# A change to a kernel

A Trainium2 kernel in Tile. Each change is traced through the code before it is run; then its result is given, and at the end why.

## The inputs

From the reference program:

~~~python
D_MODEL = 1024
BATCH = 1
SEQ = 128
DEPTH = 2
DEC_BATCH = 1
DEC_SEQ = 256
PAST_LEN = 128
GRID_W = 64
N_EVEN = (DEPTH + 1) // 2
N_ODD = DEPTH // 2
MLA_HEADS = 8
Q_LORA = 384
KV_LORA = 256
QK_NOPE = 64
QK_ROPE = 32
V_HEAD = 64
CONV_CH = 512
CONV_W = 31
CONV_PAD = CONV_W // 2
GQA_HEADS = 16
GQA_KV_HEADS = 4
GQA_HEAD_DIM = 64
D_FF = 2816
MACARON = 0.5
N_MOD = 9
Q_BLOCK = 128
ROPE_BASE = 10000.0
EPS = 1e-6
IN_A = Q_LORA + KV_LORA + QK_ROPE + 2 * CONV_CH
MIX_A = MLA_HEADS * V_HEAD + CONV_CH
IN_C = (GQA_HEADS + 2 * GQA_KV_HEADS) * GQA_HEAD_DIM
MIX_C = GQA_HEADS * GQA_HEAD_DIM
kernel_name = 'hybrid_mla_conformer_gqa_diffusion_step'
~~~

The reference program's inputs, by name, type and shape:

~~~text
x_prompt: float32 [1, 128, 1024]
x_sample: float32 [1, 256, 1024]
cache_mla_ckv: float32 [1, 1, 128, 256]
cache_mla_krope: float32 [1, 1, 128, 32]
cache_gqa_k: float32 [1, 1, 128, 4, 64]
cache_gqa_v: float32 [1, 1, 128, 4, 64]
c: float32 [1, 1024]
c_ctx: float32 [1024]
g_ff1: float32 [2, 1024]
w_ff1_in: float32 [2, 1024, 5632]
w_ff1_out: float32 [2, 2816, 1024]
g_mix: float32 [2, 1024]
g_ff2: float32 [2, 1024]
w_ff2_in: float32 [2, 1024, 5632]
w_ff2_out: float32 [2, 2816, 1024]
w_mod: float32 [2, 1024, 9216]
b_mod: float32 [2, 9216]
w_in_a: float32 [1, 1024, 1696]
g_q_lora: float32 [1, 384]
w_q_up: float32 [1, 384, 768]
g_kv_lora: float32 [1, 256]
w_kv_up: float32 [1, 256, 1024]
w_dw: float32 [1, 31, 512]
b_dw: float32 [1, 512]
g_conv_ln: float32 [1, 512]
b_conv_ln: float32 [1, 512]
w_out_a: float32 [1, 1024, 1024]
w_in_c: float32 [1, 1024, 1536]
g_q_head: float32 [1, 64]
g_k_head: float32 [1, 64]
w_out_c: float32 [1, 1024, 1024]
g_final: float32 [1024]
~~~

## The kernel

This version passes the check below. Parts that the changes do not touch are left out, as marked.

~~~python
from collections import deque
import concourse.bass as bass
import concourse.tile as tile
from concourse import mybir
F32 = mybir.dt.float32
F32R = mybir.dt.float32r
BF16 = mybir.dt.bfloat16
I32 = mybir.dt.int32
AF = mybir.ActivationFunctionType
ALU = mybir.AluOpType
AX = mybir.AxisListType
PSUM = bass.MemoryType.PSUM
P = 128
D = 1024
ND = D // P
DFF = 2816
NF = DFF // P
NH = NF // 2
T = 384
TL = 256
TC = T - TL
TB = T + 2
UN = 2048
EPS = 1e-6
NRAW = 3
NRAWM = 2
BG1 = 4
BG2 = 8
PN = 2
NPC = 1
EV = 0
PB = (4, 2, 2)
ORD = (0, 1, 2, 3, 4, 5, 6)
FPOS = (4, 3, 2, 1)
NP_A = 0
NP_FFN = 512
NP_MIX = 1024
SEG = ((0, TL, 0), (TL, T, 1))
# ... lines 39 to 46 stand in the diff
class Step:
# ... lines 48 to 58 stand in the diff
    def run(self):
        nc, tc, a = self.nc, self.tc, self.a
        with tc.tile_pool(name="const", bufs=1) as const, \
                tc.tile_pool(name="raw", bufs=NRAW) as rawp, \
                tc.tile_pool(name="split", bufs=2) as splitp, \
                tc.tile_pool(name="tmp", bufs=2) as tmp, \
                tc.tile_pool(name="pmm", bufs=PB[0], space=PSUM) as pmm, \
                tc.tile_pool(name="ptr", bufs=PB[1], space=PSUM) as ptr, \
                tc.tile_pool(name="pax", bufs=PB[2], space=PSUM) as pax:
            self.const, self.rawp, self.splitp, self.tmp = const, rawp, splitp, tmp
            self.pmm, self.ptr, self.pax = pmm, ptr, pax
            self.body()
    def ps_mm(self):
        return self.pmm.tile([P, 512], F32, tag="mm", name="ps_mm")
    def ps_tr(self):
        return self.ptr.tile([P, 512], F32, tag="tr", name="ps_tr")
    def ps_ax(self):
        return self.pax.tile([P, 512], F32, tag="ax", name="ps_ax")
    def tb(self, tag, cols=T, bufs=None, dt=F32):
        return self.tmp.tile([P, cols], dt, tag=tag, name=tag, bufs=bufs)
    def setup(self):
        nc, a, const = self.nc, self.a, self.const
        c = lambda shape, name, dt=F32: const.tile(shape, dt, tag=name, name=name)
        self.vec = c([P, NV], "vec")
        self.cst = c([P, NK], "cst")
        self.X = c([P, ND, T], "X")
        self.Hh = c([P, ND, TB], "Hh", F32R)
        self.Hl = c([P, ND, TB], "Hl", F32R)
        self.R = c([P, T], "R")
        self.ssq = c([P, T], "ssq")
        self.epad = c([P, ND, 32], "epad")
        nc.scalar.dma_start(out=self.vec, in_=a["vec"])
        nc.scalar.dma_start(out=self.cst, in_=a["cst"])
        nc.vector.memset(self.epad, 0.0)
        self.hsel = self.cst[:, K_HSEL:K_HSEL + 2]
        self.one = self.cst[:, K_COL:K_COL + 1]
        self.ident = self.cst[:, K_ID:K_ID + P]
        self.ones = self.cst[:, K_ONE:K_ONE + P]
        nc.scalar.activation(self.epad[:, :, 0:2],
                             self.vec[:, V_C:V_C + 2 * ND].rearrange("p (k c) -> p k c", c=2), AF.Silu)
    def load_e(self):
        self.eb = self.ffnp.tile([P, 2, D], F32, tag="eb", name="eb")
        self.nc.scalar.dma_start(out=self.eb, in_=self.a["cc"].unsqueeze(0).to_broadcast([P, 2, D]))
        self.nc.scalar.activation(self.eb, self.eb, AF.Silu)
# ... lines 103 to 109 stand in the diff
            units = rings[r]
            while loaded[r] < min(n, len(units)):
                s = units[loaded[r]]
                pool = self.rawp if r == "raw" else self.ffnp
# ... lines 114 to 122 stand in the diff
            s.lo = self.splitp.tile([P, UN], F32R, tag="lo", name="wlo")
            n = s.cols
            self.nc.scalar.copy(s.hi[:, :n], s.raw[:, :n])
            m = n - self.npool * n // UN
            for eng, c0, c1 in ((self.nc.gpsimd, m, n), (self.nc.vector, 0, m)):
                if c1 > c0:
                    eng.tensor_tensor(out=s.lo[:, c0:c1], in0=s.raw[:, c0:c1],
                                      in1=s.hi[:, c0:c1].bitcast(F32), op=ALU.subtract)
            done_split.add(id(s))
        consumed = set()
        def retire():
# ... lines 134 to 140 stand in the diff
            for x in steps[i:]:
                if x.ap is not None and x.split:
                    if id(x) not in done_split:
                        if x.raw is None:
                            break
                        split(x)
                        consumed.add(id(x))
                        retire()
                    want += 1
                    if want == 2:
                        break
            if prev is not None and prev.post:
                prev.post()
            if s.mm:
                s.mm(s)
            while self.mid:
# ... lines 157 to 163 stand in the diff
            prev = s
        if prev is not None and prev.post:
            prev.post()
        while self.later:
            due, self.later = self.later, []
            for f in due:
                f()
    def pop_mid(self):
        if self.mid:
            self.mid.pop(0)()
    def pop_bg(self, n):
        for _ in range(n):
# ... lines 176 to 180 left out
            self.bg.insert(1, q) if len(self.bg) else self.bg.append(q)
    def mm3(self, out, hi, lo, rh, rl, start, stop):
        mm = self.nc.tensor.matmul
        mm(out, lhsT=lo, rhs=rh, start=start, stop=False)
        mm(out, lhsT=hi, rhs=rl, start=False, stop=False)
        mm(out, lhsT=hi, rhs=rh, start=False, stop=stop)
    def mod_steps(self, l, v):
        nc = self.nc
        st = {}
        def mm_u(u):
            def mm(s):
                if u == 0:
                    st["ps"] = self.ps_ax()
                ps = st["ps"]
                for kk in range(2):
                    for j in range(4):
                        nc.tensor.matmul(ps[32 * j:32 * j + 32, 0:256],
                                         lhsT=self.epad[:, 2 * u + kk, :],
                                         rhs=s.raw[:, kk * D + 256 * j:kk * D + 256 * j + 256],
                                         start=(u == 0 and kk == 0), stop=(u == 3 and kk == 1),
                                         tile_position=(0, 32 * j))
            return mm
        def post():
            sb = self.tb("g")[:, 0:256]
            nc.scalar.copy(sb, st["ps"][:, 0:256])
            def fin():
                ps = self.ps_ax()
                for h in range(2):
                    nc.tensor.matmul(ps[:, 8 * h:8 * h + 8], lhsT=sb[:, P * h:P * h + P],
                                     rhs=self.cst[:, K_MSEL:K_MSEL + 8], start=True, stop=True)
                m = self.const.tile([P, ND, 2], F32, tag=f"mod{l}_{v}", name=f"mod{l}_{v}")
                o = V_BMOD + (l * 9 + v) * ND
                b = self.vec[:, o:o + ND].rearrange("p (j h) -> p h j", h=2).unsqueeze(3)
                nc.vector.tensor_tensor(out=m.rearrange("p (j h) c -> p h j c", h=2),
                                        in0=ps[:, 0:16].rearrange("p (h j c) -> p h j c", h=2, c=2),
# ... lines 216 to 227 stand in the diff
                for d in range(2):
                    for c in range(2):
                        out = raw[:, d]
                        if c == 0:
                            out = self.ffnp.tile([P, D], BF16, tag="junk", name="junk")
                        nc.vector.scalar_tensor_tensor(out=out, in0=raw[:, d], scalar=1.0, in1=self.eb[:, c],
                                                       op0=ALU.mult, op1=ALU.mult,
                                                       accum_out=st["m"][:, 2 * u + d, c:c + 1])
            return go
        def post():
            m = st["m"]
            o = V_BMOD + (l * 9 + v) * ND
            nc.vector.tensor_tensor(out=m, in0=m, in1=self.vec[:, o:o + ND].unsqueeze(2).to_broadcast([P, ND, 2]),
                                    op=ALU.add)
            self.mod_finish(l, v, m)
        return [Step(self.a["wmt"][l, v, u], UN, False, unit(u), post if u == 3 else None, "rawm") for u in range(4)]
    def mod_finish(self, l, v, m):
        nc = self.nc
        if v in (SC1, SCM, SC2):
            g = {SC1: V_GF1, SCM: V_GMIX, SC2: V_GF2}[v] + l * ND
            nc.vector.scalar_tensor_tensor(
                out=m, in0=m, scalar=1.0,
                in1=self.vec[:, g:g + ND].unsqueeze(2).to_broadcast([P, ND, 2]),
                op0=ALU.add, op1=ALU.mult)
# ... lines 252 to 270 stand in the diff
        if d == 0:
            nc.scalar.activation(self.ssq, self.X[:, d, :], AF.Square)
        else:
            sq = self.tb("sq", 399)[:, :T]
            nc.scalar.activation(sq, self.X[:, d, :], AF.Square)
            nc.gpsimd.tensor_tensor(out=self.ssq, in0=self.ssq, in1=sq, op=ALU.add)
    def sum_r(self):
        ps = self.ps_ax()
        for t in range(3):
            self.nc.tensor.matmul(ps[:, t:t + 1], lhsT=self.ssq[:, t * P:t * P + P], rhs=self.one, start=True, stop=True)
        r = self.tb("r3", 3)
        self.rsqrt(r, ps[:, 0:3], 3, 1.0 / D)
        self.spread(self.R, r)
    def spread(self, out, r):
        ps = self.ps_ax()
        g = r.shape[1] // 3
        n = P // g
        for t in range(3):
            for i in range(g):
                kw = {"tile_position": (0, n * i)} if g > 1 else {}
                self.nc.tensor.matmul(ps[n * i:n * i + n, t * P:t * P + P],
                                      lhsT=r[:, g * t + i:g * t + i + 1].to_broadcast([P, n]), rhs=self.ident,
                                      start=True, stop=True, **kw)
        self.nc.scalar.copy(out, ps[:, :T])
    def rsqrt(self, out, src, n, scale):
        ve = self.nc.vector
        v, w = self.tb("rsv", 16)[:, :n], self.tb("rsw", 16)[:, :n]
        ve.tensor_scalar(out=v, in0=src, scalar1=scale, scalar2=EPS, op0=ALU.mult, op1=ALU.add)
        ve.tensor_scalar(out=out.bitcast(I32), in0=v.bitcast(I32), scalar1=-0.5, scalar2=float(0x5F3759DF),
                         op0=ALU.mult, op1=ALU.add)
        for _ in range(3):
            ve.tensor_tensor(out=w, in0=out, in1=out, op=ALU.mult)
            ve.scalar_tensor_tensor(out=w, in0=w, scalar=-0.5, in1=v, op0=ALU.mult, op1=ALU.mult)
            ve.scalar_tensor_tensor(out=out, in0=w, scalar=1.5, in1=out, op0=ALU.add, op1=ALU.mult)
    def resid(self, d, ps, gate, nxt):
        nc = self.nc
        for s0, s1, c in SEG:
            nc.vector.scalar_tensor_tensor(
# ... lines 309 to 315 stand in the diff
    def ffn(self, l, which, fill_in, fill_out, nxt, before=()):
        nc = self.nc
        wi, wo = self.a["wi"][l, which], self.a["wo"][l, which]
        gkey = (l, (G1, G2)[which])
# ... lines 320 to 341 stand in the diff
                    nc.vector.tensor_copy(ba, pa[:, T:TB])
                    ta = self.tb("ta")
                    nc.vector.tensor_tensor(out=ta, in0=pa[:, :T], in1=self.R, op=ALU.mult)
                    sa = self.tb("sa")
                    for s0, s1, c in SEG:
                        nc.scalar.activation(sa[:, s0:s1], ta[:, s0:s1], AF.Silu, bias=ba[:, c:c + 1])
                    bb = self.tb("bb", 2)
                    nc.vector.tensor_copy(bb, pb[:, T:TB])
                    t2 = self.tb("t2")
                    nc.vector.tensor_tensor(out=t2, in0=pb[:, :T], in1=self.R, op=ALU.mult)
                    g = self.tb("g")
                    for s0, s1, c in SEG:
                        nc.vector.scalar_tensor_tensor(
                            out=g[:, s0:s1], in0=t2[:, s0:s1], scalar=bb[:, c:c + 1], in1=sa[:, s0:s1],
# ... lines 356 to 362 stand in the diff
                        st["p"] = self.ps_mm()
                    hi = s.hi[:, :NH * P].rearrange("p (k m) -> p k m", m=P)
                    lo = s.lo[:, :NH * P].rearrange("p (k m) -> p k m", m=P)
                    for k in range(NH):
                        f = h * NH + k
                        self.mm3(st["p"][:, :T], hi[:, k], lo[:, k], Gh[:, f], Gl[:, f], f == 0, f == NF - 1)
                def post():
                    self.resid(d, st["p"], self.mods[gkey], nxt)
                return Step(wo[d, h], NH * P, True, mm, post if h else None)
            fill = deque(fill_in)
# ... lines 373 to 378 stand in the diff
            steps.extend(fill)
            fill = deque(fill_out)
            n, m = len(fill), 0
            for d in range(ND):
                st = {}
                for h in range(2):
                    steps.append(out_step(d, h, st))
                    while fill and m < (2 * d + h + 1) * n / (2 * ND - 2):
                        steps.append(fill.popleft())
                        m += 1
            steps.extend(fill)
            self.stream(steps)
    def in_unit(self, ap, posts):
        st = {}
        def mm(s):
            ps = [self.ps_mm() for _ in posts]
            st["p"] = ps
            hi = s.hi.rearrange("p (a k m) -> p a k m", a=2, m=P)
            lo = s.lo.rearrange("p (a k m) -> p a k m", a=2, m=P)
            for k in range(ND):
                for i, p in enumerate(ps):
                    self.mm3(p[:, :TB], hi[:, i, k], lo[:, i, k], self.Hh[:, k], self.Hl[:, k],
                             k == 0, k == ND - 1)
                if k == 4:
                    self.pop_mid()
        def post():
            for f, p in zip(posts, st["p"]):
                f(p)
        return Step(ap, UN, True, mm, post)
    def norm_in(self, ps, out):
        nc = self.nc
        b = self.tb("ba", 2)
        nc.vector.tensor_copy(b, ps[:, T:TB])
        t = self.tb("ta")
        nc.vector.tensor_tensor(out=t, in0=ps[:, :T], in1=self.R, op=ALU.mult)
        for s0, s1, c in SEG:
# ... lines 415 to 425 left out
    def attention(self, pool, heads, MXh, MXl, pairs):
        nc = self.nc
        S = {}
# ... lines 429 to 434 left out
                    kw = {"tile_position": (rows.start, 0)} if pairs else {}
# ... lines 436 to 439 left out
        def softmax(h):
            s0, s1 = S.pop(h)
            sc, nsc = heads[h][4], heads[h][5]
# ... lines 443 to 464 left out
        def pv(hs):
            pts = []
            for h in hs:
# ... lines 468 to 470 left out
                ta, tb = self.ps_tr(), self.ps_tr()
# ... lines 472 to 500 left out
    def out_steps(self, w, MXh, MXl, gate, nxt):
        steps = []
        def step(u):
            st = {}
            def mm(s):
                hi = s.hi.rearrange("p (a k m) -> p a k m", a=2, m=P)
                lo = s.lo.rearrange("p (a k m) -> p a k m", a=2, m=P)
                st["p"] = [self.ps_mm(), self.ps_mm()]
                for k in range(ND):
                    for i, p in enumerate(st["p"]):
                        self.mm3(p[:, :T], hi[:, i, k], lo[:, i, k], MXh[:, k], MXl[:, k], k == 0, k == ND - 1)
            def post():
                for i, p in enumerate(st["p"]):
                    self.resid(2 * u + i, p, gate(), nxt)
            return Step(w[u], UN, True, mm, post)
        return [step(u) for u in range(ND // 2)]
    def mixer_a(self, l, fill, nxt):
        nc, a, tc = self.nc, self.a, self.tc
        with tc.tile_pool(name="ma", bufs=1, reuse_waits="tile") as mp:
# ... lines 520 to 526 left out
            with tc.tile_pool(name="map", bufs=1, reuse_waits="tile") as pp:
# ... lines 528 to 541 left out
                def p_cq(i):
                    def f(ps):
# ... lines 544 to 552 left out
                        if i == 2:
                            def sums():
# ... lines 555 to 560 left out
                                sc = float(96) ** -0.5
# ... lines 562 to 567 left out
                    def f(ps):
                        self.norm_in(ps, cat[:, i, P:512])
                        sq = pp.tile([P, T], F32, tag="sqk", name="sqk", bufs=2)
                        nc.scalar.activation(sq, cat[:, i, P:512], AF.Square)
                        kvs.append(sq)
                        if i == 1:
                            self.later.append(ckv_norm)
# ... lines 575 to 598 left out
                    def f(ps):
                        b = self.tb("ba", 2)
                        nc.vector.tensor_copy(b, ps[:, T:TB])
                        t = self.tb("ta")
                        nc.vector.tensor_tensor(out=t, in0=ps[:, :T], in1=self.R, op=ALU.mult)
                        ua[j] = (t, b)
# ... lines 605 to 607 left out
                    def f(ps):
                        b = self.tb("bb", 2)
                        nc.vector.tensor_copy(b, ps[:, T:TB])
                        t = self.tb("t2")
                        nc.vector.tensor_tensor(out=t, in0=ps[:, :T], in1=self.R, op=ALU.mult)
                        g = self.tb("sa")
                        for s0, s1, c in SEG:
                            nc.scalar.activation(g[:, s0:s1], t[:, s0:s1], AF.Sigmoid, bias=b[:, c:c + 1])
                        at, ab = ua[j]
                        for (s0, s1, c), o in zip(SEG, (15, 286)):
                            nc.vector.scalar_tensor_tensor(out=ub[j][:, o:o + s1 - s0], in0=at[:, s0:s1],
                                                           scalar=ab[:, c:c + 1], in1=g[:, s0:s1],
                                                           op0=ALU.add, op1=ALU.mult)
                        taps(j)
# ... lines 622 to 642 left out
                def q_step(u):
                    st = {}
                    def mm(s):
                        hi = s.hi[:, :1536].rearrange("p (h k m) -> p h k m", h=4, m=P)
                        lo = s.lo[:, :1536].rearrange("p (h k m) -> p h k m", h=4, m=P)
                        st["p"] = []
                        for h in range(4):
                            p = self.ps_mm()
                            st["p"].append(p)
                            for k in range(3):
                                self.mm3(p[:, :T], hi[:, h, k], lo[:, h, k], cqh[:, k], cql[:, k], k == 0, k == 2)
                    def post():
                        for h, p in enumerate(st["p"]):
                            nc.vector.tensor_tensor(out=qT[4 * u + h], in0=p[:, :T], in1=ropeq[:, h % 2], op=ALU.mult)
                    return Step(a["wqu"][u], 1536, True, mm, post)
                def kv_step():
                    st = {}
                    def mm(s):
                        hi = s.hi.rearrange("p (k m) -> p k m", k=2)
# ... lines 662 to 681 left out
                def bg(s):
                    post = s.post
                    def f():
                        if post:
                            post()
                        self.pop_bg(BG1)
                    s.post = f
                    return s
                steps = [self.in_unit(w[j], [p_ua(j), p_ub(j)]) for j in range(4)]
# ... lines 691 to 693 left out
                steps = [steps[i] for i in ORD]
# ... lines 695 to 702 left out
            with tc.tile_pool(name="maa", bufs=1, reuse_waits="tile") as ap:
# ... lines 704 to 750 left out
    def mixer_c(self, l, fill, nxt):
        nc, a, tc = self.nc, self.a, self.tc
        with tc.tile_pool(name="mc", bufs=1, reuse_waits="tile") as mp:
# ... lines 754 to 758 left out
            sc = [t1([P, 6], f"sc{i}") for i in range(8)]
# ... lines 760 to 771 left out
            st = {}
# ... lines 773 to 794 left out
                def f(ps):
                    vb = mp.tile([P, T], F32, tag="vb", name="vb", bufs=2)
                    self.norm_in(ps, vb)
                    nc.scalar.dma_start(out=a["o_gv"][i], in_=vb[:, TL:T])
                    def tr():
                        p = self.ps_tr()
                        for t in range(3):
                            nc.tensor.transpose(p[:, t * P:t * P + P], vb[:, t * P:t * P + P], self.ident)
                        nc.vector.tensor_copy(Vt[:, 1:4, i * P:i * P + P],
                                              p[:, 0:T].rearrange("p (a b) -> p a b", b=P))
                    self.later.append(tr)
                return f
            def p_q(i):
                def f(ps):
                    qb = mp.tile([P, T], F32, tag="qb", name="qb", bufs=2)
                    self.norm_in(ps, qb)
                    sq = mp.tile([P, T], F32, tag="sqq", name="sqq", bufs=3)
                    nc.scalar.activation(sq, qb, AF.Square)
                    self.rope(qb[:, :TL], ropeq[:, 0], ropeq[:, 1], SWAP16, qT[i][:, :TL], mp)
                    nc.scalar.activation(qT[i][:, TL:T], qb[:, TL:T], AF.Copy, scale=gq)
                    def sums():
                        ps = self.ps_ax()
                        p = ps[:, 0:6].rearrange("p (h t) -> p h t", t=3)
                        for t in range(3):
                            nc.tensor.matmul(p[:, :, t], lhsT=sq[:, t * P:t * P + P],
                                             rhs=self.hsel, start=True, stop=True)
                        self.rsqrt(sc[i], ps[:, 0:6], 6, 1.0 / 64)
                        nc.vector.tensor_scalar(out=nsc[i], in0=sc[i], scalar1=-0.125, scalar2=None, op0=ALU.mult)
                        nc.vector.tensor_scalar(out=sc[i], in0=sc[i], scalar1=0.125, scalar2=None, op0=ALU.mult)
                    self.later.append(sums)
                return f
            posts = [p_k(0), p_k(1), p_v(0), p_v(1)] + [p_q(i) for i in range(8)]
            steps = []
            fill = list(fill)
            for u in range(6):
                steps.append(self.in_unit(a["wic"][u], posts[2 * u:2 * u + 2]))
                if fill:
                    steps.append(fill.pop(0))
            self.stream(steps + fill)
            heads = []
            for i in range(8):
                for h in range(2):
                    kv = 2 * (i % 2) + h
                    V = lambda kt, kv=kv: Vt[:, kt, 64 * kv:64 * kv + 64]
                    heads.append((qT[i], kT[i % 2], slice(64 * h, 64 * h + 64), V, sc[i][:, 3 * h:3 * h + 3],
                                  nsc[i][:, 3 * h:3 * h + 3], i, h))
            self.attention(mp, heads, MXh, MXl, True)
            self.stream(self.out_steps(a["woc"], MXh, MXl, lambda: self.mods[l, GM], nxt))
# ... lines 843 to 860 stand in the diff
        self.ffn(0, 1, W(0, G2) + W(1, SC1, SH1), W(1, G1, SCM), (1, SH1, SC1))
        self.ffn(1, 0, W(1, SHM, GM, SC2), W(1, SH2), (1, SHM, SCM))
        self.npool = NP_MIX
        self.mixer_c(1, M(1, G2), (1, SH2, SC2))
        self.npool = NP_FFN
        self.ffn(1, 1, [], [], None)
        while self.mid:
            self.mid.pop(0)()
        for d in range(ND):
            y = self.tb("ta")
            nc.vector.scalar_tensor_tensor(out=y, in0=self.X[:, d], scalar=self.v(V_GFIN + d), in1=self.R,
                                           op0=ALU.mult, op1=ALU.mult)
            nc.sync.dma_start(out=a["y"][d], in_=y)
_OUTS = {"y": (ND, P, T), "o_ckv": (2, P, TC), "o_kr": (32, TC), "o_gk": (2, P, TC), "o_gv": (2, P, TC)}
def _rope_tables(np, dim, n=TL, width=64):
# ... lines 876 to 878 left out
    pos = (np.repeat(np.arange(n // width), width), np.tile(np.arange(width), n // width))
    cos, sin = np.zeros((dim, n), np.float32), np.zeros((dim, n), np.float32)
    for r in range(dim):
        ang = pos[r // half].astype(np.float32) * inv[r % q].astype(np.float32)
        cos[r] = np.cos(ang)
        sin[r] = np.sin(ang) * (-1 if r % half < q else 1)
    return cos, sin
def _layout(np, i):
    f = lambda x: np.ascontiguousarray(x, dtype=np.float32)
    i = {k: np.asarray(v) for k, v in i.items()}
    tok = np.concatenate([i["x_sample"][0], i["x_prompt"][0]], 0)
    out = {"x": f(tok.T.reshape(ND, P, T).transpose(1, 0, 2))}
    wi = np.stack([i["w_ff1_in"], i["w_ff2_in"]], 1)
    out["wi"] = f(wi.reshape(2, 2, ND, P, 2, NF, P).transpose(0, 1, 5, 3, 4, 2, 6)).reshape(2, 2, NF, P, UN)
# ... lines 893 to 900 stand in the diff
    col = lambda x: f(x).reshape(-1, P).T
    vec = np.zeros((P, NV), np.float32)
    for l in range(2):
        vec[:, V_GF1 + 8 * l:][:, :8] = col(i["g_ff1"][l])
        vec[:, V_GMIX + 8 * l:][:, :8] = col(i["g_mix"][l])
        vec[:, V_GF2 + 8 * l:][:, :8] = col(i["g_ff2"][l])
        vec[:, V_BMOD + 72 * l:][:, :72] = col(i["b_mod"][l])
    vec[:, V_GFIN:][:, :8] = col(i["g_final"])
    vec[:, V_C:V_C + 16:2] = col(i["c"][0])
    vec[:, V_C + 1:V_C + 16:2] = col(i["c_ctx"])
    vec[:, V_GQL:][:, :3] = col(i["g_q_lora"][0])
    vec[:, V_GKVL:][:, :2] = col(i["g_kv_lora"][0])
    vec[:, V_BDW:][:, :4] = col(i["b_dw"][0])
    vec[:, V_GLN:][:, :4] = col(i["g_conv_ln"][0])
    vec[:, V_BLN:][:, :4] = col(i["b_conv_ln"][0])
    vec[:, V_WDW:][:, :124] = i["w_dw"][0].reshape(31, 4, P).transpose(2, 1, 0).reshape(P, 124)
    vec[:, V_GQH] = np.concatenate([i["g_q_head"][0]] * 2)
    vec[:, V_GKH] = np.concatenate([i["g_k_head"][0]] * 2)
    out["vec"] = vec
    cst = np.zeros((P, NK), np.float32)
    cst[:, K_ID:K_ID + P] = np.eye(P)
    cst[:, K_ONE:K_ONE + P] = 1.0 / D
    cst[:64, K_HSEL] = cst[64:, K_HSEL + 1] = 1.0
# ... lines 924 to 930 stand in the diff
    rq = np.ones((P, 2, T), np.float32)
    for par, r, w in ((0, 64, 96), (1, 32, 0)):
        rq[r:r + 32, par, :TL], rq[w:w + 32, par, :TL], rq[w:w + 32, par, TL:] = ca, sa, 0.0
    out["ropeaq"] = rq
    cc, sc = _rope_tables(np, 64)
    out["ropec"] = f(np.stack([np.concatenate([cc, cc]), np.concatenate([sc, sc])], 1))
    tiles = lambda w: f(w.reshape(-1, P, w.shape[1] // P, P).transpose(2, 1, 0, 3))
    w = i["w_in_a"][0]
    kr = np.concatenate([w[:, 640:672]] * 4, 1)
    u = w[:, 672:].reshape(D, 2, 4, P).transpose(0, 2, 1, 3).reshape(D, 1024)
    w = tiles(np.concatenate([u, w[:, 384:640], kr, w[:, :384]], 1))
    out["wia"] = f(w.reshape(7, 2, P, D).transpose(0, 2, 1, 3)).reshape(7, P, UN)
    w = i["w_q_up"][0].reshape(384, 8, 96)
# ... lines 944 to 950 left out
    out["wqu"] = f(wq.reshape(3, P, 2, 4, P).transpose(2, 1, 3, 0, 4)).reshape(2, P, 1536)
    w = i["w_kv_up"][0].reshape(2, P, 8, 2, 64)
    out["wkvu"] = f(w.transpose(1, 0, 3, 2, 4)).reshape(P, UN)
    pair = lambda w: f(tiles(w).reshape(-1, 2, P, D).transpose(0, 2, 1, 3)).reshape(-1, P, UN)
# ... lines 955 to 957 left out
    q = w[:, :1024].reshape(D, 16, 64)[:, order].reshape(D, 1024)
    out["wic"] = pair(np.concatenate([w[:, 1024:], q], 1))
    out["woc"] = pair(i["w_out_c"][0].reshape(16, 64, D)[order].reshape(D, D))
    out["cckv"] = f(i["cache_mla_ckv"][0, 0].T.reshape(2, P, P).transpose(1, 0, 2))
    out["ckr"] = f(np.concatenate([i["cache_mla_krope"][0, 0].T] * 4))
    out["cgk"] = f(i["cache_gqa_k"][0, 0].reshape(P, 256).T).reshape(2, P, P)
    out["cgv"] = f(i["cache_gqa_v"][0, 0].reshape(P, 256))
    return out
def kernel(**inputs):
    import numpy as np
    import concourse.bacc as bacc
    from concourse.bass_utils import run_bass_kernel_spmd
    arrays = _layout(np, inputs)
    nc = bacc.Bacc("TRN2", target_bir_lowering=False, num_devices=1)
    aps = {k: nc.dram_tensor(k, v.shape, F32, kind="ExternalInput").ap() for k, v in arrays.items()}
    for k, s in _OUTS.items():
        aps[k] = nc.dram_tensor(k, s, F32, kind="ExternalOutput").ap()
    with tile.TileContext(nc) as tc:
        Trunk(nc, tc, aps).run()
    r = run_bass_kernel_spmd(nc, [arrays], core_ids=[0]).results[0]
    y = np.asarray(r["y"]).reshape(D, T).T
    return (np.ascontiguousarray(y[None, TL:]), np.ascontiguousarray(y[None, :TL]),
            np.ascontiguousarray(np.asarray(r["o_ckv"]).reshape(256, TC).T)[None, None],
            np.ascontiguousarray(np.asarray(r["o_kr"]).T)[None, None],
            np.ascontiguousarray(np.asarray(r["o_gk"]).reshape(256, TC).T).reshape(1, 1, TC, 4, 64),
            np.ascontiguousarray(np.asarray(r["o_gv"]).reshape(256, TC).T).reshape(1, 1, TC, 4, 64))
~~~

## The check

Each version is built for the chip and then run in the instruction-level simulator with its race detector on. The run must end, and the outputs must be finite and agree with the reference within bounds. A version can fail by a data race, a semaphore race, a deadlock, NaN or inf, wrong values, a read of memory that it has not written, or a refusal by the build. The simulator fills memory that was never written with NaN and refuses most reads of bytes that still belong to an earlier tile. Tile gives a tile its slot at its first write; tiles of one tag take their slots in the order in which the code first writes them, while other ready work may be reordered; a deadlock over slots is found when the kernel is built. The race detector takes semaphore waits and drains, with what follows from them, as order. Queue order serves between TensorE's matmuls and transposes, except in the row-tile case below; on another engine it does not order a compute instruction's write after an earlier compute instruction's read, whatever the distance. It also counts as data races, when nothing orders them, two engines on one PSUM bank and 32-partition quadrant, reads included; two matmuls from different row tiles of one tiling mode into one bank and quadrant; and two Pool instructions in which different Q7 cores both read or both write the same 16 partitions, the cores being counted from each operand's start partition. A wait on an engine's compute instruction covers its earlier compute instructions. Most reads of SBUF or PSUM bytes last written under another tensor's name are refused, padding included.

## Change 1, to the kernel above

~~~diff
--- before.py
+++ after.py
@@ -39,8 +39,8 @@
 V_GF1, V_GMIX, V_GF2, V_GFIN, V_BMOD, V_C = 0, 16, 32, 48, 56, 200
 V_GQL, V_GKVL, V_BDW, V_GLN, V_BLN, V_WDW, V_GQH, V_GKH = 216, 219, 221, 225, 229, 233, 357, 358
 NV = 359
-K_ID, K_ONE, K_HSEL, K_COL, K_MSEL = 0, 128, 256, 258, 259
-NK = 267
+K_ID, K_ONE, K_HSEL, K_COL, K_MSEL, K_GSUM = 0, 128, 256, 258, 259, 267
+NK = 269
 SH1, SC1, G1, SHM, SCM, GM, SH2, SC2, G2 = range(9)
 SWAP8 = [(i // 16) * 16 + (i % 16 + 8) % 16 for i in range(32)]
 SWAP16 = [(i + 16) % 32 for i in range(32)]
@@ -48,11 +48,14 @@
     def __init__(self, ap=None, cols=0, split=True, mm=None, post=None, ring="raw"):
         self.ap, self.cols, self.split, self.mm, self.post, self.ring = ap, cols, split, mm, post, ring
         self.raw = self.hi = self.lo = None
+        self.pos = 1000
+        self.then = None
 class Trunk:
     def __init__(self, nc, tc, a):
         self.nc, self.tc, self.a = nc, tc, a
         self.mods = {}
         self.npool = 0
+        self.early = []
         self.later = []
         self.mid = []
         self.bg = []
@@ -103,7 +106,8 @@
     def v(self, off, n=1):
         return self.vec[:, off:off + n]
     def stream(self, steps):
-        rings = {r: [s for s in steps if s.ap is not None and s.ring == r] for r in ("raw", "rawm")}
+        rings = {r: sorted([s for s in steps if s.ap is not None and s.ring == r], key=lambda s: s.pos)
+                 for r in ("raw", "rawm")}
         depth = {"raw": NRAW, "rawm": NRAWM}
         loaded = {r: 0 for r in rings}
         def dma(r, n):
@@ -114,9 +118,12 @@
                 s.raw = pool.tile([P, UN], F32, tag=r, name=r, bufs=depth[r])
                 self.nc.sync.dma_start(out=s.raw[:, :s.cols], in_=s.ap)
                 loaded[r] += 1
+                if s.then:
+                    s.then()
         used = {r: 0 for r in rings}
-        for r in rings:
-            dma(r, depth[r])
+        i = 0
+        first = min([k for k, s in enumerate(steps) if s.ring == "rawm"], default=0)
+        dma("raw", NRAW)
         done_split = set()
         def split(s):
             s.hi = self.splitp.tile([P, UN], F32R, tag="hi", name="whi")
@@ -134,7 +141,8 @@
             for r, units in rings.items():
                 while used[r] < len(units) and id(units[used[r]]) in consumed:
                     used[r] += 1
-                dma(r, used[r] + depth[r])
+                if r == "raw" or i + 4 >= first:
+                    dma(r, used[r] + depth[r])
         prev = None
         for i, s in enumerate(steps):
             want = 0
@@ -157,7 +165,7 @@
                 self.mid.pop(0)()
             if s.ap is not None and not s.split:
                 consumed.add(id(s))
-                retire()
+            retire()
             due, self.later = self.later, []
             for f in due:
                 f()
@@ -216,12 +224,57 @@
                                         in1=b.to_broadcast([P, 2, 4, 2]), op=ALU.add)
                 self.mod_finish(l, v, m)
             self.later.append(fin)
-        return [Step(self.a["wm"][[(0, SC1), (0, SH1), (0, SH2), (1, G2)].index((l, v)), u], UN, False, mm_u(u), post if u == 3 else None) for u in range(4)]
+        return [Step(self.a["wm"][[(0, SH2), (1, G2)].index((l, v)), u], UN, False, mm_u(u), post if u == 3 else None) for u in range(4)]
+    def start_steps(self):
+        nc = self.nc
+        m = self.const.tile([P, ND, 2, 2], F32, tag="mstart", name="mstart")
+        def step(d):
+            st = {}
+            def mm(s):
+                ps = st["ps"] = self.ps_ax()
+                for kk in range(2):
+                    for j in range(4):
+                        k = 2 * j + kk
+                        nc.tensor.matmul(ps[32 * j:32 * j + 32, 0:256], lhsT=self.epad[:, k, :],
+                                         rhs=s.raw[:, k * 256:k * 256 + 256], start=(kk == 0), stop=(kk == 1),
+                                         tile_position=(0, 32 * j))
+            def post():
+                sb = self.tb("g")[:, 0:256]
+                nc.scalar.copy(sb, st["ps"][:, 0:256])
+                def fin():
+                    ps = self.ps_ax()
+                    for h in range(2):
+                        nc.tensor.matmul(ps[:, 2 * h:2 * h + 2], lhsT=sb[:, P * h:P * h + P],
+                                         rhs=self.cst[:, K_GSUM:K_GSUM + 2], start=True, stop=True)
+                    b = self.vec[:, V_BMOD:V_BMOD + 2 * ND].rearrange("p (v d) -> p d v", v=2)[:, d].unsqueeze(2)
+                    nc.vector.tensor_tensor(out=m[:, d], in0=ps[:, 0:4].rearrange("p (v c) -> p v c", v=2),
+                                            in1=b.to_broadcast([P, 2, 2]), op=ALU.add)
+                    nc.vector.tensor_scalar(out=m[:, d, SC1], in0=m[:, d, SC1], scalar1=1.0,
+                                            scalar2=self.v(V_GF1 + d), op0=ALU.add, op1=ALU.mult)
+                    self.make_h(d, m[:, d, SH1], m[:, d, SC1])
+                    if d == 5:
+                        self.mid.append(self.sum_r)
+                    for f in self.early:
+                        if f.hi is not None:
+                            f.upto(f, d + 1)
+                self.later.append(fin)
+            s = Step(self.a["wm0"][d], UN, False, mm, post)
+            s.pos = 2 * d
+            if d < 4:
+                s.then = lambda: load_x(2 * d)
+            return s
+        def load_x(d):
+            nc.sync.dma_start(out=self.X[:, d:d + 2], in_=self.a["x"][:, d:d + 2])
+            for i in range(2):
+                self.square(d + i)
+        return [step(d) for d in range(ND)] + [Step()]
     def mod_ve_steps(self, l, v):
         nc = self.nc
         st = {}
         def unit(u):
             def go(s):
+                if self.eb is None:
+                    self.load_e()
                 if u == 0:
                     st["m"] = self.const.tile([P, ND, 2], F32, tag=f"mod{l}_{v}", name=f"mod{l}_{v}")
                 raw = s.raw.rearrange("p (d k) -> p d k", d=2)
@@ -252,19 +305,16 @@
         elif v in (G1, G2):
             nc.vector.tensor_scalar(out=m, in0=m, scalar1=0.5, scalar2=None, op0=ALU.mult)
         self.mods[l, v] = m
-    def make_h(self, d, l, sh, sc):
-        nc = self.nc
-        gm = self.mods[l, sc]
-        if d == 0:
-            s = self.mods[l, sh]
-            nc.scalar.copy(self.Hh[:, :, T:TB], s)
-            nc.vector.tensor_tensor(out=self.Hl[:, :, T:TB], in0=s,
-                                    in1=self.Hh[:, :, T:TB].bitcast(F32), op=ALU.subtract)
+    def make_h(self, d, sh, gm):
+        nc = self.nc
+        nc.scalar.copy(self.Hh[:, d, T:TB], sh)
+        nc.vector.tensor_tensor(out=self.Hl[:, d, T:TB], in0=sh, in1=self.Hh[:, d, T:TB].bitcast(F32),
+                                op=ALU.subtract)
         for s0, s1, c in SEG:
-            nc.scalar.activation(self.Hh[:, d, s0:s1], self.X[:, d, s0:s1], AF.Copy, scale=gm[:, d, c:c + 1])
+            nc.scalar.activation(self.Hh[:, d, s0:s1], self.X[:, d, s0:s1], AF.Copy, scale=gm[:, c:c + 1])
         for s0, s1, c in SEG:
             nc.vector.scalar_tensor_tensor(
-                out=self.Hl[:, d, s0:s1], in0=self.X[:, d, s0:s1], scalar=gm[:, d, c:c + 1],
+                out=self.Hl[:, d, s0:s1], in0=self.X[:, d, s0:s1], scalar=gm[:, c:c + 1],
                 in1=self.Hh[:, d, s0:s1].bitcast(F32), op0=ALU.mult, op1=ALU.subtract)
     def square(self, d):
         nc = self.nc
@@ -309,7 +359,8 @@
                 out=self.X[:, d, s0:s1], in0=ps[:, s0:s1], scalar=gate[:, d, c:c + 1],
                 in1=self.X[:, d, s0:s1], op0=ALU.mult, op1=ALU.add)
         if nxt is not None:
-            self.make_h(d, *nxt)
+            l, sh, sc = nxt
+            self.make_h(d, self.mods[l, sh][:, d], self.mods[l, sc][:, d])
         self.square(d)
         if d == ND - 1:
             self.mid.append(self.sum_r)
@@ -320,22 +371,24 @@
         steps = list(before)
         with self.tc.tile_pool(name=f"ffn{l}{which}", bufs=1, reuse_waits="tile") as fp:
             self.ffnp = fp
-            self.load_e()
+            self.eb = None
             Gh = fp.tile([P, NF, T], F32R, tag="Gh", name="Gh")
             Gl = fp.tile([P, NF, T], F32R, tag="Gl", name="Gl")
             def in_step(f):
                 st = {}
-                def mm(s):
-                    pa, pb = self.ps_mm(), self.ps_mm()
-                    st["p"] = (pa, pb)
+                def upto(s, n):
+                    if "p" not in st:
+                        st["p"] = (self.ps_mm(), self.ps_mm())
+                        st["k"] = 0
                     hi = s.hi.rearrange("p (a k m) -> p a k m", a=2, m=P)
                     lo = s.lo.rearrange("p (a k m) -> p a k m", a=2, m=P)
-                    for k in range(ND):
-                        for i, p in enumerate((pa, pb)):
+                    for k in range(st["k"], n):
+                        for i, p in enumerate(st["p"]):
                             self.mm3(p[:, :TB], hi[:, i, k], lo[:, i, k], self.Hh[:, k], self.Hl[:, k],
                                      k == 0, k == ND - 1)
                         if k == 4:
                             self.pop_mid()
+                    st["k"] = n
                 def post():
                     pa, pb = st["p"]
                     ba = self.tb("ba", 2)
@@ -356,7 +409,9 @@
                             op0=ALU.add, op1=ALU.mult)
                     nc.scalar.copy(Gh[:, f], g)
                     nc.vector.tensor_tensor(out=Gl[:, f], in0=g, in1=Gh[:, f].bitcast(F32), op=ALU.subtract)
-                return Step(wi[f], UN, True, mm, post)
+                step = Step(wi[f], UN, True, lambda s: upto(s, ND), post)
+                step.upto = upto
+                return step
             def out_step(d, h, st):
                 def mm(s):
                     if h == 0:
@@ -373,6 +428,9 @@
             n, m = len(fill), 0
             for f in range(NF):
                 steps.append(in_step(f))
+                if before and f < 2:
+                    steps[-1].pos = 2 * f + 1
+                    self.early.append(steps[-1])
                 while fill and m < (f + 1) * n / (NF - 3):
                     steps.append(fill.popleft())
                     m += 1
@@ -843,18 +901,10 @@
     def body(self):
         nc, a = self.nc, self.a
         self.setup()
-        nc.sync.dma_start(out=self.X, in_=a["x"])
         M = lambda l, *vs: [s for v in vs for s in self.mod_steps(l, v)]
         W = lambda l, *vs: [s for v in vs for s in self.mod_ve_steps(l, v)]
-        for d in range(ND):
-            self.square(d)
-        def h0(s):
-            self.sum_r()
-            for d in range(ND):
-                self.make_h(d, 0, SH1, SC1)
-        first = M(0, SC1, SH1) + [Step(), Step(), Step(mm=h0)]
-        self.npool = NP_FFN
-        self.ffn(0, 0, W(0, G1, SCM, SHM), W(0, GM, SC2), (0, SHM, SCM), first)
+        self.sum_r()
+        self.ffn(0, 0, W(0, G1, SCM, SHM), W(0, GM, SC2), (0, SHM, SCM), self.start_steps())
         self.npool = NP_MIX
         self.mixer_a(0, M(0, SH2), (0, SH2, SC2))
         self.npool = NP_FFN
@@ -893,8 +943,10 @@
     wo = np.stack([i["w_ff1_out"], i["w_ff2_out"]], 1)
     out["wo"] = f(wo.reshape(2, 2, 2, NH, P, ND, P).transpose(0, 1, 5, 2, 4, 3, 6)).reshape(2, 2, ND, 2, P, NH * P)
     wm = i["w_mod"].reshape(2, 4, 2, P, 9, D)
-    pe = [(0, SC1), (0, SH1), (0, SH2), (1, G2)]
+    pe = [(0, SH2), (1, G2)]
     out["wm"] = f(np.stack([wm[l, :, :, :, v].transpose(0, 2, 1, 3).reshape(4, P, UN) for l, v in pe]))
+    wm = i["w_mod"][0, :, :2 * D].reshape(ND, P, 2, ND, P)
+    out["wm0"] = f(wm.transpose(3, 1, 0, 2, 4)).reshape(ND, P, UN)
     wm = i["w_mod"].reshape(2, D, 9, 4, 2, P)
     out["wmt"] = f(wm.transpose(0, 2, 3, 5, 4, 1)).reshape(2, 9, 4, P, UN)
     out["cc"] = f(np.stack([i["c"][0], i["c_ctx"]]))
@@ -924,7 +976,7 @@
     cst[:, K_COL] = 1.0
     for j in range(4):
         for c in range(2):
-            cst[32 * j + c, K_MSEL + 2 * j + c] = 1.0
+            cst[32 * j + c, K_MSEL + 2 * j + c] = cst[32 * j + c, K_GSUM + c] = 1.0
     out["cst"] = cst
     ca, sa = _rope_tables(np, 32)
     out["ropea"] = f(np.stack([np.concatenate([ca] * 4), np.concatenate([sa] * 4)], 1))
~~~

### Trace

1. The hunks, in order.
 - Constants: `K_GSUM = 267`, `NK = 269`; `cst` gains two columns.
 - `Step` gains `pos` and `then`; `Trunk` gains `early`.
 - `stream`: rings are sorted by `pos`, `then` runs after each load, `rawm` loads are delayed by `first`, and `retire()` runs at every step.
 - `mod_steps`: the `wm` index list shrinks to two entries.
 - `start_steps`: new tile `mstart`, `ps_ax` banks, the tag "g", X loaded by column pairs, and `square` calls.
 - `mod_ve_steps`: `load_e` becomes lazy.
 - `make_h` takes slices, and `resid` passes them.
 - `ffn`: `upto` gives partial accumulation in `ps_mm`; two steps get an odd `pos` and join `early`.
 - `body`: the X load and the squares go, and `self.sum_r()` stands directly after `setup`.
 - `_layout`: `wm` with two entries, new `wm0`, and the `K_GSUM` columns.

2. Constants. `K_MSEL` covers 259 to 266, so 267 and 268 are free, and `NK = 269` holds them. The host writes row 32j+c, column `K_GSUM + c`, for j in 0..3. The product with `sb` therefore sums four quadrants for each c. Every other row is zero, and every row of `sb` is finite because `epad` is 32 columns wide with zeros beyond column 2. The selector is sound.

3. Ring order. The start steps have pos 0, 2, 4, ..., 14; the first two FFN steps have 1 and 3; the rest have 1000. The sort is stable, so raw loads run wm0[0], wi[0], wm0[1], wi[1], wm0[2], wm0[3], and so on. Does the ring stall with three slots? Trip 0: `dma("raw", NRAW)` loads the first three. The split loop reaches wi[0], which has `raw`, and splits it; wi[1] has `raw is None`, so it breaks. After `mm`, wm0[0] is consumed and `used` becomes 2, so loading goes up to 5: wi[1], wm0[2], wm0[3]. These take the slots of wm0[0], wi[0] and wm0[1]. The last of them must wait for the matmuls of step 1, which depend only on already loaded wm0[1]. Trip 1 splits wi[1], and wm0[1] is read. No cycle appears.

4. Split slots. The tags "hi" and "lo" have two slots each. wi[0] and wi[1] hold both through the start. From step 1 on, the look-ahead counts both as done, `want == 2` breaks, and no third split is written before wi[0] has run. This closes.

5. X and the squares inside the stream. `s.then = lambda: load_x(2 * d)` closes over the parameter of `step(d)`, so each step has its own d. wm0[0] loads X columns 0 and 1, wm0[1] loads 2 and 3, wm0[2] loads 4 and 5, wm0[3] loads 6 and 7. `square(0)` writes `ssq` with an activation; d = 1 to 7 add on gpsimd. All four fire by the end of trip 0. `fin` of step 0 is appended by the post run in trip 1 and runs at the end of trip 1, so `make_h(0)` reads X[0] after its DMA. Tile sees each dependency.

6. Partial sums. `fin(0)` calls `f.upto(f, 1)` on wi[0] and wi[1], both split by trip 1. Each opens two `ps_mm` tiles: four tiles, and `PB[0] = 4`. Every tile is its own bank, so one group's start cannot clear another's bits, which the Trainium skill's PSUM page gives per bank and quadrant. `fin(d)` adds k = d; `fin(7)` runs in trip 8, the empty `Step()`. In trip 9 `upto(s, 8)` has an empty range, and the post reads complete sums. The next `ps_mm` pair, for wi[2], follows the post of wi[0] in the code. No slot deadlock.

7. `start_steps` matmuls. Output quadrant j takes k = 2j and 2j+1, with start at kk = 0 and stop at kk = 1, each a 32-partition column tile. The first start in a quadrant clears only that quadrant, as the PSUM page measures. `epad[:, k, :]` is 128 by 32 and the rhs 128 by 256, so all eight k are summed. `wm0[d]` is [p, k, v, m] flattened, so columns 0 to 127 are SH1 and 128 to 255 SC1, matching h = 0 and 1 and `m[:, d, SH1]`, `m[:, d, SC1]`. The bias rearrangement "p (v d) -> p d v" picks v*8 + d. The values agree.

8. `make_h` and `resid`. `m[:, d, SH1]` is [P, 2], and `gm[:, c:c + 1]` is one column. Later calls slice `self.mods[l, sh][:, d]`, also [P, 2]. The bias columns T and T+1 of `Hh` are now written per d, before `upto` reads that k. The forms are legal.

9. `sum_r` inside the start. `if d == 5: self.mid.append(self.sum_r)` runs at the end of trip 6, and the `mid` queue is emptied in trip 7, or at k == 4 of some `upto` if one falls first. `ssq` has had all eight squares since trip 0. R is therefore ready well before wi[0]'s post. This call alone supplies everything the FFN needs.

10. Lazy `load_e`. `self.eb = None` at each FFN, and the first `go` loads it, before its reads. An FFN with no fill loads none and reads none. The two remaining `mod_steps` users, (0, SH2) and (1, G2), match the `wm` list. This closes.

11. `body`. The order is `self.setup()`, the two lambdas, `self.sum_r()`, then `self.ffn(..., self.start_steps())`. Who writes `ssq` before that `sum_r`? `setup` only creates it, `self.ssq = c([P, T], "ssq")`; its one memset is on `epad`. The old `for d in range(ND): self.square(d)` is removed. The new squares are issued by `load_x`, reached only through `s.then` inside `stream`, which runs inside `ffn`. `start_steps` itself is evaluated after `sum_r` returns, and merely builds steps.

12. The read is real: `lhsT=self.ssq[:, t * P:t * P + P]` for t = 0, 1, 2 covers all 384 columns on 128 partitions, and none has been written. Can scheduling save it? No: in program order the matmul precedes `square(0)`, so the later activation is a write after this read, and must wait for it. No earlier write exists to depend on, and the tile has no slot until its first write. On every schedule the read meets unwritten bytes.

13. Would the result otherwise hide? R would be overwritten by the call of step 9 before use, so the outputs need not carry NaN. The offence is the read itself, refused either where the slot is looked up or where the matmul takes the bytes.

14. Weighing: steps 2 to 10 close; steps 11 and 12 give a fault that is certain and stands at the very start of the program, ahead of every stream. NaN met along the way is the same fault seen one stage later. The forecast is a read of never-written memory: `ssq` by the `sum_r` in `body`.

Verdict before the run: it reads memory that it has not written, or goes out of bounds (chance of passing: 3 in 100).

### Result

The version read memory that it had not written, or went out of bounds.

~~~text
RuntimeError: Attempt to read data for sbuf tensor ssq_82 (id: 12) accessed memory that's uninitialized
~~~

## Trying a fix

Steps 11 and 12 of the trace found this fault: the sbuf tensor `ssq_82` (id 12) in the message is `self.ssq`, read by the extra `self.sum_r()` in `body`. Removing that call suffices, because step 9's queued call already supplies `R`.

~~~diff
--- before.py
+++ after.py
@@ -904,5 +904,4 @@
         M = lambda l, *vs: [s for v in vs for s in self.mod_steps(l, v)]
         W = lambda l, *vs: [s for v in vs for s in self.mod_ve_steps(l, v)]
-        self.sum_r()
         self.ffn(0, 0, W(0, G1, SCM, SHM), W(0, GM, SC2), (0, SHM, SCM), self.start_steps())
         self.npool = NP_MIX
~~~

The first remaining `sum_r` is queued by `fin` of step 5 and runs in trip 7. By then every `load_x` has issued its squares, so `ssq` is whole, and `R` is written before the post of `wi[0]`. No tile is added. The risk is a second fault in the streamed start, which the early stop hid; the ring, the four `ps_mm` banks and the two `ps_ax` slots recount cleanly, and the build already succeeded. Chance of passing: 90 in 100.

The patched version passed the check.

The passing run confirms that the early read of `ssq` was the one fault standing, and that the queued `sum_r` supplies `R` in time for correct outputs. It was not run on a chip. The patch cures the fault by removing the read. It gives up no overlap and no part of what the change set out to do, since the result of the deleted call was never used.

## Why change 1 failed

The rule is the check's: a version can fail by a read of memory that it has not written, and for a matmul's operand like `ssq` here it does so whether or not the result is used. In the kernel above, the squares were issued in `body` ahead of `self.ffn`, and `h0` called `sum_r` from a step in `first`, so every read of `ssq` followed its writes.

By the code a chip would not be harmed: the stray R is overwritten by the second `sum_r` before the first FFN post reads it, and `square(0)` overwrites `ssq` whole (not run). Only the checker objects.

The trace in hindsight. Steps 11 and 12 decided it, by the real cause.

- Step 3 is false: "loading goes up to 5: wi[1], wm0[2], wm0[3]". With `used` at 2 and depth 3, five units are loaded in all, so trip 0 adds only wi[1] and wm0[2], in two freed slots. wm0[3] loads in trip 1.
- Step 5 is false: "All four fire by the end of trip 0". Three `load_x` calls do; the fourth fires in trip 1.
- Step 9 is false: "since trip 0". All eight squares are issued by the end of trip 1, still well before `sum_r` in trip 7.

None of these touches the finding, and the patched version passes with that order of loads. Step 13 left open where the refusal falls; the message shows a refused data read of `ssq`.

To carry over. When a change moves a buffer's first writes into callbacks that run inside a later call, check each reader in the enclosing function, whether it was there before or the change puts it there: a call that stands above that point, like the `self.sum_r()` that this change adds to `body`, reads bytes nobody has written.
